# A change to a kernel

A Trainium2 kernel in raw Bass. Each change is traced through the code before it is run; then its result is given, and at the end why.

## The inputs

From the reference program:

~~~python
D_MODEL = 2048
BATCH = 1
SEQ = 512
DEPTH = 2
N_MIXERS = 2
ROPE_THETA = 500000.0
NORM_EPS = 1e-6
BLOCK = 128
POS_OFFSET_MAX = 1024
NEG_INF = -1e30
MLA_HEADS = 16
MLA_Q_RANK = 512
MLA_KV_RANK = 512
MLA_NOPE = 128
MLA_ROPE = 64
MLA_V = 128
MLA_WIDTH = MLA_HEADS * MLA_V
MLA_IN = MLA_Q_RANK + MLA_KV_RANK + MLA_ROPE + MLA_WIDTH
SWA_Q_HEADS = 32
SWA_KV_HEADS = 4
SWA_GROUP = SWA_Q_HEADS // SWA_KV_HEADS
SWA_HEAD_DIM = 64
SWA_WINDOW = 128
SWA_ROPE_DIM = SWA_HEAD_DIM // 4
SWA_WIDTH = SWA_Q_HEADS * SWA_HEAD_DIM
SWA_KV_WIDTH = SWA_KV_HEADS * SWA_HEAD_DIM
SWA_IN = SWA_WIDTH + 2 * SWA_KV_WIDTH + SWA_WIDTH
N_MLA = (DEPTH + 1) // 2
N_SWA = DEPTH // 2
DEPTH_2 = 1
CHUNK = 64
D_MIX = D_MODEL
SB_WIDTH = D_MIX // 2
LRU_WIDTH = D_MIX - SB_WIDTH
SB_HEAD_DIM = 128
SB_HEADS = SB_WIDTH // SB_HEAD_DIM
LRU_BLOCKS = 8
LRU_BLOCK_DIM = LRU_WIDTH // LRU_BLOCKS
CONV_WIDTH = 4
LRU_C = 8.0
Q_BLOCK = 128
EPS = 1e-6
D_IN = 4 * SB_WIDTH + 2 * LRU_WIDTH
def setup_inputs(seed=0):
    out = dict(first_inputs(seed))
    for name, value in second_inputs(seed + 1).items():
        if name != "x":
            out[name + "_2"] = value
    return out
def setup_inputs(seed=0):
    import zlib
    import numpy as np
    out = dict(_drawn_inputs(seed))
    spreads = {}
    factors = {'layer_norm': 3.785,
     'mla_q_norm': 8.0,
     'mla_kv_norm': 7.579,
     'swa_sinks': 6.419,
     'norm_gain_2': 5.326,
     'q_norm_gain_2': 8.0,
     'k_norm_gain_2': 8.0,
     'conv_b_2': 9.647,
     'lru_b_a_2': 64.0,
     'lru_b_x_2': 64.0}
    for name, (base, spread) in spreads.items():
        noise = np.random.default_rng([zlib.crc32(name.encode()), seed]).standard_normal(out[name].shape)
        drawn = base * np.exp(spread * noise) if base else spread * noise
        out[name] = __import__('jax').numpy.asarray(drawn.astype(out[name].dtype))
    for name, factor in factors.items():
        out[name] = (out[name] * factor).astype(out[name].dtype)
    return out
~~~

## The kernel

This version passes the check below. Parts that the changes do not touch are left out, as marked.

~~~python
from contextlib import ExitStack
import numpy as np
import concourse.bass as bass
from concourse import mybir
from concourse.alu_op_type import AluOpType as ALU
F32 = mybir.dt.float32
F32R = mybir.dt.float32r
I32 = mybir.dt.int32
ACT = mybir.ActivationFunctionType
AX = mybir.AxisListType
P = 128
S = 512
D = 2048
KC = D // P
NB = S // P
EPS = 1e-6
NEG = -1e30
THETA = 500000.0
H1, R1, NOPE, ROPE1, V1 = 16, 512, 128, 64, 128
RC = R1 // P
C_KROPE, C_GATE1 = 2 * R1, 2 * R1 + ROPE1
SCALE1 = float(NOPE + ROPE1) ** -0.5
H2, KV2, HD2, ROPE2 = 32, 4, 64, 16
PAIRS = H2 // 2
PAIRS_PER_KV = PAIRS // KV2
C_K2, C_V2, C_GATE2 = H2 * HD2, H2 * HD2 + KV2 * HD2, H2 * HD2 + 2 * KV2 * HD2
SCALE2 = float(HD2) ** -0.5
H3, HD3, CONV = 8, 128, 4
SCALE3 = float(HD3) ** -0.5
LRU_C = 8.0
RAW, SPLIT, PIECES = 2, 8, 4
PIECE = 512
Q32 = 32
QUADS = P // Q32
SYNC_BANDS, SCALAR_BANDS = ((0, 1), (2, 3))
GATHER = 2 * 7 * P
SLOTS = 10 * Q32
SLOT_OF = [0, 4, 7, 9]
PAIR_SLOTS = 2 * 7 * Q32
TURN_PIECES = ((0, 0, 2), (0, 2, 2), (1, 1, 1), (1, 2, 2), (2, 2, 2), (3, 3, 1))
PHASES = {"load": (1, 0, 0), "in": (1, 1, 9), "mla": (H1 + 1, H1, 2), "out1": (KC // 2 - 1, KC // 2, 2),
          "angles2": (1, 0, 0), "norm2": (1, 0, 0), "kv": (1, 1, 4), "swa": (PAIRS + 1, PAIRS, 2),
          "out2": (KC // 2 - 1, KC // 2, 2), "norm3": (1, 0, 0), "stick": (H3 + 1, H3, 6),
          "out3": (KC // 2, KC // 2, 2)}
CONST = {}
PARAM = {}
def columns(table, sizes):
    at = 0
    for name, n in sizes:
        table[name] = slice(at, at + n)
        at += n
    return at
NCONST = columns(CONST, [("ident", P), ("ones", P), ("freq", 2), ("eps", 1), ("one", 1), ("fold", P), ("turns", 1), ("phase", 1), ("turns2", 2), ("phase2", 2), ("causal", P),
                         ("dup", 2 * P), ("rotdup", 2 * P), ("band", 3 * 2 * P), ("strict", P),
                         ("strict01", P)])
NSCON = CONST["band"].stop - CONST["dup"].start
NCON = CONST["causal"].stop
NPARAM = columns(PARAM, [("g1", KC), ("g2", KC), ("gf", KC), ("g3", KC), ("gq", RC), ("gkv", RC), ("gq3", 1),
                         ("gk3", 1), ("conv_w", CONV * H3), ("conv_b", H3), ("b_a", H3), ("b_x", H3), ("lam", H3)])
LAYERS = 3
OUTPUTS = ("out1", "out2", "out3")
LAST = KC // 2 - 1
BEFORE = {1: ("mla", H1, 0), 2: ("swa", PAIRS, 1), 3: ("stick", H3, 5)}
EARLY = 6
Y_GPSIMD = {1: range(0, 8), 2: range(4, 8), 3: range(0, 12)}
Y_WHOLE_GPSIMD = range(8, 10)
X_GROUPS = [(0, 1), (1, 2), (2, 4), (4, 8), (8, 12), (12, 16)]
STICK_TILES = [4, 5, 0, 1, 2, 3]
STEPS = {
    "load": {
        "A": ("hi0 hi1 hi2 hi3 hi4 hi5 hi6 hi7 hi8 hi9 hi10 hi11 hi12 hi13 hi14 hi15 sq0 sq1 sq2 sq3 sq4 sq5 sq6 "
              "sq7 sq8 sq9 sq10 sq11 sq12 sq13 sq14 sq15").split(),
        "V": ("zeros lo0 lo1 lo2 lo3 lo4 lo5 lo6 lo7 lo8 lo9 lo10 lo11 lo12 lo13 lo14 lo15 pos sum1 sum2 sum3 sum4 "
              "sum5 sum6 sum7 sum8 sum9 sum10 sum11 sum12 sum13 sum14 sum15").split(),
        "G": "zero".split(),
    },
# ... lines 77 to 85 stand in the diff
        "T": "s3 s2 s1 s0 t3 t2 t1 t0 values pv".split(),
        "A": "exp3 exp2 exp1 exp0 pt_hi3 pt_hi2 pt_hi1 pt_hi0 tanh turned_hi0 turned_hi1 qa_hi qb_hi v_hi0 v_hi1 v_hi2 v_hi3 kn_hi qn_hi".split(),
        "V": ("mask3 top3 minus3 mask2 top2 mask1 top1 mask0 top0 minus inv3 norm3 inv0 norm2 norm1 norm0 turned pt_lo3 "
              "pt_lo2 pt_lo1 pt_lo0 gate v_lo0 v_lo1 v_lo2 v_lo3 q_cos q_sin0 q_sin1 q_sin2 q_sin3 qr kn_ev qa_lo "
              "qb_lo kn_lo qn_lo y silu").split(),
        "G": "turned_lo0 turned_lo1".split(),
    },
    "out1": {
        "A": "sq0 sq1".split(),
        "V": "x0 x1".split(),
        "G": "sum0 sum1".split(),
    },
    "angles2": {
        "B": "cos sin".split(),
        "W": "pos sinks a00 a01 a02 a03 a04 a05 a06 a07 r0 a10 a11 a12 a13 a14 a15 a16 a17 r1".split(),
    },
    "norm2": {
        "A": "hi0 hi1 hi2 hi3 hi4 hi5 hi6 hi7 hi8 hi9 hi10 hi11 sq0 hi12 hi13 hi14 hi15 sq1".split(),
        "V": "lo0 lo1 lo2 lo3 lo4 lo5 lo6 lo7 lo8 lo9 lo10 lo11 x0 x1 lo12 lo13 lo14 lo15".split(),
        "G": "sum0 sum1".split(),
    },
    "kv": {
        "T": "norm dup0 dup1 dup2 dup3 rstd_tok v0 v1".split(),
        "A": "sum_hi root dup k_hi0 k_hi1 kd_hi0 kd_hi1 kd_hi2 kd_hi3 v_hi0 v_hi1".split(),
        "V": ("sum_lo rstd ev0 k_lo0 ev1 k_lo1 ev2 k_sin0 k_cos0 kr0 kd_lo0 k_sin1 k_cos1 kr1 kd_lo1 k_sin2 k_cos2 kr2 "
              "kd_lo2 k_sin3 k_cos3 kr3 kd_lo3 ev3 scale v_lo0 v_lo1").split(),
    },
    "swa": {
        "T": "s00 s01 s10 s11 pv_prev0 pv_prev1 t00 t01 t10 t11 pv0 pv1".split(),
        "A": ("exp00 exp01 exp02 exp03 sink0 exp10 exp11 exp12 exp13 sink1 norm0 norm1 tanh low_prev0 low_prev1 q_hi0 q_hi1 "
              "turned_hi pt_hi00 pt_hi01 pt_hi10 pt_hi11 y_low0 y_low1").split(),
        "V": ("gate ready0 minus00 minus01 ready1 minus10 minus11 sum0 inv0 lo_prev sum1 inv1 turned q_cos q_turn q_sin qr "
              "end_sum00 end_sum01 end_sum10 end_sum11 q_lo0 q_lo1 sum_prev00 sum_prev01 sum_prev10 sum_prev11 y_prev silu pt_lo00 pt_lo01 pt_lo10 pt_lo11 "
              "y_sum00 y_sum01 y_sum10 y_sum11 y").split(),
        "G": "sink keys pair".split(),
    },
    "out2": {
        "A": "sq0 sq_f0 sq1 sq_f1".split(),
        "V": "x0 x1".split(),
        "G": "sum0 sum_f0 sum1 sum_f1".split(),
    },
    "norm3": {
        "T": "norm norm_b".split(),
        "A": ("hi0 hi1 hi2 hi3 hi4 hi5 hi6 hi7 hi8 hi9 hi10 hi11 sq0 sq_f0 hi12 hi13 hi14 hi15 sq1 sq_f1 sum_hi "
              "sum_hi_b root root_b abs exp").split(),
        "V": ("gains lo0 lo1 lo2 lo3 lo4 lo5 lo6 lo7 lo8 lo9 lo10 lo11 x0 x1 lo12 lo13 lo14 lo15 sum_lo sum_lo_b rstd mean_a mean_b "
              "rstd_a rstd_b rate0 rate1 rate2 rate3 rate4 rate5 rate6 rate7 rate8 rate9 rate10 rate11 rate12 "
              "rate13 rate14 rate15 rate16 rate17 rate18 rate19 rate20 rate21 rate22").split(),
        "G": "sum0 sum_f0 sum1 sum_f1".split(),
    },
    "stick": {
        "T": "z3 z2 z1 z0 t3 t2 t1 t0 lru pv q_norm k_norm vt".split(),
        "A": ("tanh_s abs3 exp3 abs2 exp2 abs1 exp1 abs0 exp0 ln3 ln2 ln1 ln0 v_hi weights3 tanh_e weights2 pt_hi3_e "
              "pt_hi2_e weights1 weights0 xc_hi w_hi pt_hi3 pt_hi2 pt_hi1 pt_hi0 tanh_l turned_hi tanh_r tanh_i q_sq q_sq_hi "
              "a tanh_a m q_root q_hi k_sq k_sq_hi k_root k_hi v_hi_e").split(),
        "V": ("gate silu_s sp3 seen3 after3 log_w3 masked3 sp2 seen2 after2 log_w2 masked2 sp1 seen1 after1 log_w1 "
              "masked1 sp0 seen0 after0 log_w0 masked0 v_lo pt_lo3_e pt_lo2_e xl_ev conv0 conv1 conv2 conv3 turned xc_lo w_lo "
              "pt_lo3 pt_lo2 pt_lo1 pt_lo0 silu_e gl_ev silu_l turned_lo log_a q_ev y q_sq_lo a2 m2 ix u h y_lru q_rms qn "
              "k_ev q_lo k_sq_lo v_ev k_rms kn k_lo v_turned v_lo_e").split(),
    },
    "out3": {
        "V": "old0 x0 old1 x1".split(),
    },
}
ENGINES = "TAVGBW"
class Steps:
    def __init__(self, table):
        self.table = table
        self.base = {}
        total = {e: 0 for e in ENGINES}
# ... lines 156 to 160 left out
        engine, name = step.split(".")
# ... lines 162 to 165 left out
        self.eng, self.me, self.sems, self.steps = eng, me, sems, steps
# ... lines 167 to 172 left out
    def at(self, step, body=None, phase=None):
        return (self.sems[step[0]],
                self.steps.value(phase or self.name, step, self.i if body is None else body))
# ... lines 176 to 185 left out
    at, found = 0, []
# ... lines 187 to 194 left out
        at = 0
# ... lines 196 to 200 left out
        self.per, self.at = PHASES[phase][2], at + k
# ... lines 202 to 280 left out
def build(nc, x, positions, sinks, params, consts, w, out):
# ... lines 282 to 285 left out
    with ExitStack() as ctx:
# ... lines 287 to 310 left out
        with ExitStack() as scope:
            c_hi, c_lo = sb("c_hi", [P, 2 * RC, S], F32R, scope), sb("c_lo", [P, 2 * RC, S], F32R, scope)
# ... lines 313 to 315 left out
            kr_hi, kr_lo = sb("kr_hi", [P, S], F32R, scope), sb("kr_lo", [P, S], F32R, scope)
# ... lines 317 to 319 left out
            kn_hi, kn_lo = sb("kn_hi", [P, S], F32R, scope), sb("kn_lo", [P, S], F32R, scope)
# ... lines 321 to 326 left out
            scaled_table, acc_q, acc_kv = prob[:, 0:S], acc, prob[:, S:2 * S]
            c_raw = y_out
            top, minus, total, inv = (sb(n, [P, NB], F32, scope) for n in ("top", "minus", "total", "inv"))
            q_scale, root_tok, rstd_tok = sb("q_scale", [P, NB], F32, scope), sb("root_tok", [P, 2 * NB], F32, scope), sb("rstd_tok", [P, 2 * NB], F32, scope)
# ... lines 331 to 334 left out
            k_sum, k_low, kt_hi, kt_lo = angle, early_b[0:ROPE1, :], q_stack_a, qn_lo
# ... lines 336 to 409 left out
        def up_parts(tile):
            r = raw[:, tile.slot, :]
            if tile.odd:
                return (r[:, 0:RC * NOPE].rearrange("p (c n) -> p c n", c=RC),
                        r[:, RC * NOPE:4 * RC * NOPE].rearrange("p (c n) -> p c n", c=RC))
            return (r[:, 0:2 * RC * P].rearrange("p (c n) -> p c n", c=RC),
                    r[:, 2 * RC * P:3 * RC * P].rearrange("p (c n) -> p c n", c=RC))
# ... lines 417 to 464 left out
        def split(buf, tile, p):
            n = 2 * V1 if tile.phase == "mla" and tile.k == 1 and tile.odd and p in VALUES else P
            return buf[:, tile.piece_slot(p), :].rearrange("p (c n) -> p c n", n=n)
# ... lines 468 to 486 left out
        def stacked(tile, p):
            return tile.phase == "in" and tile.k == KROPE
# ... lines 489 to 497 left out
        def multiply(q, tile, p, psum, a_hi, a_lo, chunk, start, stop, before=lambda chunk: None,
                     chunks=range(PIECE // P), counted=1):
# ... lines 500 to 510 left out
        def multiply_tile(q, tile, psum, before=lambda chunk: None):
# ... lines 512 to 515 left out
        def copy_hi(q, out, in_, step, scale=1.0, rest=False):
            q.eng.activation(out, in_, ACT.Copy if isinstance(scale, float) else ACT.Identity,
                             scale=scale).then_inc(*q.did(step, rest))
        def sub_lo(q, out, in_, hi_part, step):
            q.eng.tensor_tensor(out, in_, hi_part.bitcast(F32), ALU.subtract).then_inc(*q.did(step))
# ... lines 521 to 527 left out
        def loop(eng, a, b, step=1):
# ... lines 529 to 539 left out
            q = Program(eng, "S", sems, steps)
# ... lines 541 to 584 left out
        def load_y(q, n, part):
            attention, units, last = BEFORE[n]
            stores = sum(BEFORE[m][1] - 1 for m in range(1, n)) + (4 * part + 4 if n < 3 and part < 3 else units - 1)
# ... lines 588 to 709 left out
        def load_A(q):
# ... lines 711 to 713 left out
            def x_hi(chunks):
                for j in chunks:
                    x_arrived(q, j)
                    copy_hi(q, act_hi[:, j, :], xT[:, j, :], f"hi{j}", g("g1", j))
            q.eng.wait_ge(*q.at("G.zero"))
# ... lines 719 to 732 left out
        def load_V(q):
# ... lines 734 to 739 left out
            q.eng.memset(kn_hi[:, :].bitcast(F32), 0.0).then_inc(*q.did("zeros"))
# ... lines 741 to 755 left out
        def sum_V(q, j):
# ... lines 757 to 759 left out
            if j > 1:
                q.eng.wait_ge(*q.at(f"V.sum{j - 1}"))
            q.eng.tensor_tensor(acc[:, :], xT[:, 0, :] if j == 1 else acc[:, :], xT[:, j, :],
                                ALU.add).then_inc(*q.did(f"sum{j}"))
        def angles_V(q, psum, freq, cos_arg, sin_arg, tmp):
            for n, arg in enumerate((cos_arg, sin_arg)):
                angle_V(q, n, psum, freq, arg, tmp, c("turns2", n), c("phase2", n))
        def angle_V(q, n, psum, freq, arg, tmp, turns, phase):
            two_pi = 2 * np.pi
            c1 = 6.28125
            c2 = float(np.float32(np.round((two_pi - c1) * 2 ** 20) / 2 ** 20))
            c3 = two_pi - c1 - c2
            magic = 1.5 * 2 ** 23
            q.eng.tensor_scalar(arg, psum, freq, 1 / two_pi, ALU.mult, ALU.mult).then_inc(*q.did(f"a{n}0"))
            q.eng.wait_ge(*q.at(f"{q.me}.a{n}0"))
            q.eng.tensor_scalar(tmp, arg, turns, magic, ALU.add, ALU.add).then_inc(*q.did(f"a{n}1"))
            q.eng.wait_ge(*q.at(f"{q.me}.a{n}1"))
            q.eng.tensor_scalar(tmp, tmp, -magic, None, ALU.add).then_inc(*q.did(f"a{n}2"))
            q.eng.wait_ge(*q.at(f"{q.me}.a{n}2"))
            q.eng.tensor_scalar(arg, psum, freq, None, ALU.mult).then_inc(*q.did(f"a{n}3"))
            q.eng.wait_ge(*q.at(f"{q.me}.a{n}3"))
            q.eng.scalar_tensor_tensor(arg, tmp, -c1, arg, ALU.mult, ALU.add).then_inc(*q.did(f"a{n}4"))
            q.eng.wait_ge(*q.at(f"{q.me}.a{n}4"))
            q.eng.scalar_tensor_tensor(arg, tmp, -c2, arg, ALU.mult, ALU.add).then_inc(*q.did(f"a{n}5"))
            q.eng.wait_ge(*q.at(f"{q.me}.a{n}5"))
            q.eng.scalar_tensor_tensor(arg, tmp, -c3, arg, ALU.mult, ALU.add).then_inc(*q.did(f"a{n}6"))
            q.eng.wait_ge(*q.at(f"{q.me}.a{n}6"))
            q.eng.tensor_scalar(arg, arg, phase, 3.14159250, ALU.add, ALU.min).then_inc(*q.did(f"a{n}7"))
            q.eng.wait_ge(*q.at(f"{q.me}.a{n}7"))
            q.eng.tensor_scalar(arg, arg, -3.14159250, None, ALU.max).then_inc(*q.did(f"r{n}"))
            q.eng.wait_ge(*q.at(f"{q.me}.r{n}"))
        def load_G(q):
            q.body("load", 0)
            q.eng.memset(acc[:, 0:1], 0.0).then_inc(*q.did("zero"))
        def sum_G(q, j, first, into, source):
            q.eng.wait_ge(*q.at(source))
            s = square[:, j % 2, :]
            if not first:
                q.eng.wait_ge(*q.at(f"G.sum{j - 1}"))
                q.eng.tensor_tensor(into, into, s, ALU.add).then_inc(*q.did(f"sum{j}"))
            else:
                q.eng.tensor_copy(into, s).then_inc(*q.did(f"sum{j}"))
        KROPE = 2 * RC
        IN_BANK = [pp[0], pp[1], ps[0], ps[1], ps[2], po, pp[1], ps[0], ps[1]]
        WARM = 10
        def in_T(q):
            q.body("in", 0)
            def first_gate(p):
                multiply(q, Tile("mla", 0, 0), p, pp[0], act_hi, act_lo, 4 * p, p == 0, p == PIECES - 1)
            q.eng.wait_ge(*q.at("V.zeros", phase="load", body=0))
            for _ in range(WARM):
                q.eng.matmul(pt[0][:, :], kn_hi[:, 0:P], kn_hi[:, :], start=True, stop=True)
            for m in range(2 * PIECES):
                p, k = divmod(m, 2)
                multiply(q, Tile("in", 0, k), p, pp[k], act_hi, act_lo, 4 * p, p == 0, p == PIECES - 1,
                         (lambda ch: q.eng.wait_ge(*q.at(f"V.lo{ch}", phase="load", body=0))) if k == 0 else lambda ch: None)
            for k in range(2, KROPE + 1):
                if k >= 6:
                    q.eng.wait_ge(*q.at(f"V.ev{k - 5}"))
                if k < KROPE:
                    multiply_tile(q, Tile("in", 0, k), IN_BANK[k])
                else:
                    for p in range(PIECES):
                        multiply_stacked(q, Tile("in", 0, k), p, IN_BANK[k], act_hi, act_lo, 4 * p, p == 0, p == PIECES - 1)
                if k == 3:
                    q.eng.wait_ge(*q.at("A.ones"))
                    q.eng.wait_ge(*q.at("V.sum_lo"))
                    column_sums(q, pt[1], (kn_hi[:, :], kn_lo[:, :])).then_inc(*q.did("norm"))
            def norm_of_tokens(sums, at):
                for b in range(NB):
                    m = q.eng.matmul(ps[2][:, at + b:at + b + 1], sums[:, b * P:(b + 1) * P], c("ones")[:, 0:1], start=True, stop=True)
# ... lines 831 to 839 stand in the diff
            norm_of_tokens(acc_kv, NB).then_inc(*q.did("norm_tok"))
            first_gate(3)
        def rms_A(q, psum, width, source, step, out):
            q.eng.wait_ge(*q.at(source))
            q.eng.activation(out, psum[:, :], ACT.Sqrt, bias=c("eps", 0), scale=1.0 / width).then_inc(*q.did(step))
        def in_A(q):
            q.body("in", 0)
            for p in range(PIECES):
                hi(q, Tile("in", 0, 4), p)
            q.eng.wait_ge(*q.at(f"V.sum{KC - 1}", phase="load"))
            copy_hi(q, ones_r, c("ones"), "ones")
            copy_hi(q, kn_hi[:, :], acc[:, :], "sum_hi")
            rms_A(q, pt[1], D, "T.norm", "root", root[:, :])
            for k in range(KROPE + 1):
                nxt = Tile("in", 0, k + 5) if k < KROPE - 4 else Tile("mla", 0, 0) if k == KROPE - 4 else None
                if nxt:
                    for p in range(PIECES):
                        hi(q, nxt, p)
                if k == KROPE:
                    multiplied(q, Tile("in", 0, k))
                    q.eng.activation(k_low, IN_BANK[k][ROPE1:P, :], ACT.Copy).then_inc(*q.did("k_low"))
# ... lines 861 to 866 stand in the diff
                    if k >= 2:
                        q.eng.wait_ge(*q.at(f"G.sum{k - 2}"))
                    q.eng.activation(square[:, k % 2, :], c_raw[:, k % 2, :], ACT.Square).then_inc(*q.did(f"sq{k}"))
                if k == 2:
                    q.eng.wait_ge(*q.at("V.r0"))
                    q.eng.activation(rope_table[:, :], angle[:, :], ACT.Sin).then_inc(*q.did("table"))
                    q.eng.wait_ge(*q.at("A.table"))
                    q.eng.activation(rope_sin[0:ROPE1, :], rope_table[ROPE1:P, :], ACT.Copy)
                    q.eng.activation(rope_sin[ROPE1:P, :], rope_table[ROPE1:P, :], ACT.Copy).then_inc(*q.did("rope_sin"))
                if k == 4:
                    q.eng.wait_ge(*q.at("V.scaled"))
# ... lines 878 to 885 stand in the diff
            q.eng.wait_ge(*q.at("T.norm_tok"))
            q.eng.activation(root_tok[:, :], ps[2][:, 0:2 * NB], ACT.Sqrt, bias=c("eps", 0), scale=1.0 / R1).then_inc(*q.did("root_tok"))
            q.eng.activation(top[:, 0:1], c("one", 0), ACT.Tanh)
        def in_V(q):
            q.body("in", 0)
            for p in range(PIECES):
                lo(q, Tile("in", 0, 4), p)
            q.eng.wait_ge(*q.at("A.sum_hi"))
            sub_lo(q, kn_lo[:, :], acc[:, :], kn_hi[:, :], "sum_lo")
            q.eng.wait_ge(*q.at("A.root"))
            q.eng.reciprocal(rstd[:, :], root[:, :]).then_inc(*q.did("rstd"))
            q.eng.wait_ge(*q.at("V.rstd"))
            for k in range(KROPE + 1):
                nxt = Tile("in", 0, k + 5) if k < KROPE - 4 else Tile("mla", 0, 0) if k == KROPE - 4 else None
                if nxt and k:
                    for p in range(PIECES):
                        lo(q, nxt, p)
                multiplied(q, Tile("in", 0, k))
                if k in (2, 3, 4, 5, 6, 7):
                    q.eng.wait_ge(*q.at(f"A.sq{k - 2}"))
                if k == KROPE:
                    q.eng.wait_ge(*q.at("A.k_low"))
                    q.eng.tensor_tensor(k_sum[0:ROPE1, :], IN_BANK[k][0:ROPE1, :], k_low, ALU.add).then_inc(*q.did("k_sum0"))
                    q.eng.tensor_tensor(k_sum[ROPE1:P, :], IN_BANK[k][0:ROPE1, :], k_low, ALU.add).then_inc(*q.did("k_sum1"))
                    q.eng.wait_ge(*q.at("V.k_sum1"))
                    q.eng.tensor_tensor(k_sum[:, :], k_sum[:, :], scaled_table, ALU.mult).then_inc(*q.did(f"ev{k}"))
                else:
                    q.eng.tensor_tensor(c_raw[:, k % 2, :], IN_BANK[k][:, :], rstd[:, :], ALU.mult).then_inc(*q.did(f"ev{k}"))
                if k < KROPE:
                    q.eng.wait_ge(*q.at(f"A.hi{k}"))
                    gain = g("gq", k) if k < RC else g("gkv", k - RC)
                    q.eng.scalar_tensor_tensor(c_lo[:, k, :], c_raw[:, k % 2, :], gain,
                                                        c_hi[:, k, :].bitcast(F32), ALU.mult, ALU.subtract).then_inc(*q.did(f"lo{k}"))
                if k == 0:
                    for p in range(PIECES):
                        lo(q, nxt, p)
                if k == 1:
                    angle_V(q, 0, pos_f, c("freq", 0), angle[:, :], root[:, :], c("turns", 0), c("phase", 0))
                if k == 3:
                    q.eng.wait_ge(*q.at("A.table"))
                    q.eng.tensor_tensor(scaled_table, rope_table[:, :], rstd[:, :], ALU.mult).then_inc(*q.did("scaled"))
                if k == 0:
# ... lines 928 to 937 stand in the diff
            q.eng.reciprocal(rstd_kv[:, :], root[:, :]).then_inc(*q.did("rkv"))
            q.eng.wait_ge(*q.at("A.kr_hi"))
            sub_lo(q, kr_lo[:, :], pt[1][:, :], kr_hi[:, :], "kr_lo")
            q.eng.wait_ge(*q.at("A.root_tok"))
            q.eng.reciprocal(rstd_tok[:, :], root_tok[:, :]).then_inc(*q.did("rstd_tok"))
            q.eng.wait_ge(*q.at("V.rstd_tok"))
            q.eng.tensor_scalar(q_scale[:, :], rstd_tok[:, 0:NB], SCALE1, None, ALU.mult).then_inc(*q.did("scale"))
        def in_G(q):
            q.body("in", 0)
            q.eng.wait_ge(*q.at("T.norm"))
            for k in range(KROPE):
                into = acc_q[:, :] if k < RC else acc_kv
                if k == RC:
                    q.eng.wait_ge(*q.at(f"G.sum{k - 1}"))
                sum_G(q, k, k % RC == 0, into, f"A.sq{k}")
        OFF = [b * (b + 1) // 2 * P for b in range(NB)]
        SCORE = [ps[0][:, 0:256], ps[0][:, 256:512], ps[1][:, 0:384], ps[2][:, 0:512]]
        PT_BANK = [pt[1][:, 2 * P:], pt[1], pt[0], pt[1]]
        def query_block(pT, b):
            if b == 0:
                return pT[:, 0:P].rearrange("p (j n) -> p j n", j=1)
            return pT[:, P:P + NB * PT_STEP].rearrange("p (j n) -> p j n", n=PT_STEP)[:, 0:b + 1, (b - 1) * P:b * P]
        def blocks_of(weights, j, first, n):
            at = OFF[first]
            step = OFF[first + 1] - at if n > 1 else P
            rows = weights[:, at:at + n * step] if n > 1 else weights[:, at + j * P:at + (j + 1) * P]
            rows = rows.rearrange("p (b n) -> p b n", b=n)
            cols = rows[:, :, j * P:(j + 1) * P] if n > 1 else rows
            return cols.rearrange("p b (g n) -> p b g n", n=Q32)
        def turn_blocks(q, weights, step):
            for j, first, n in TURN_PIECES:
                slot = SLOT_OF[j] + first - j
                out_ = turned[:, 0:QUADS * SLOTS].rearrange("p (g n) -> p g n", g=QUADS)[:, :, slot * Q32:(slot + n) * Q32]
                m = q.eng.transpose(out_.rearrange("p g (b n) -> p b g n", n=Q32), blocks_of(weights, j, first, n))
            m.then_inc(*q.did(step))
        def gather_dmas(q, run, bands, landed=s_turned):
            for half in range(2):
                for a in (2 * half, 2 * half + 1):
                    for k in bands:
                        q.eng.dma_start(gathered[k * Q32:(k + 1) * Q32, a * run:(a + 1) * run],
                                        turned[a * Q32:(a + 1) * Q32, k * run:(k + 1) * run]).then_inc(landed[half], 16)
        def half_of(tile, half):
            return tile[:, 2 * half * SLOTS:2 * (half + 1) * SLOTS]
        def keys_of(pT, j):
            quads = pT[:, 0:QUADS * SLOTS].rearrange("p (a n) -> p a n", a=QUADS)
            return quads[:, :, SLOT_OF[j] * Q32:(SLOT_OF[j] + NB - j) * Q32]
        def queries_of(bank, j):
            return bank[:, :].rearrange("p (a n) -> p a n", a=QUADS)[:, :, j * Q32:P]
        def token_order(quads):
            return quads.rearrange("p (a b n) -> p b a n", a=QUADS, n=Q32)
        def as_tokens(tokens):
            return tokens.rearrange("p (b a n) -> p b a n", a=QUADS, n=Q32)
        def values_of(i_odd):
            return slice(V1, 2 * V1) if i_odd else slice(0, V1)
        def mla_T(q, i, proj, attn, odd):
            q.body("mla", i)
            gate_tile, up = Tile("mla", i, 0), Tile("mla", i, 1, odd)
            def gate_piece(p, chunks=range(PIECE // P)):
                if proj:
                    multiply(q, gate_tile, p, pp[0], act_hi, act_lo, 4 * p, p == 0, p == PIECES - 1, chunks=chunks)
            def up_piece(kind, psum):
                multiply(q, up, up_piece_of(up, kind), psum, c_hi, c_lo, RC if kind == KN else 0, True, True)
            def values():
                q.eng.wait_ge(s_lo, up.count(VALUES[-1]))
                for b in range(NB):
                    o = ps[b // 2][:, b % 2 * 2 * V1:(b % 2 + 1) * 2 * V1]
                    t_ = slice(b * P, (b + 1) * P)
                    for p in VALUES:
                        for n in range(2):
                            s, cols, ch = up.piece_slot(p), slice(n * 2 * V1, (n + 1) * 2 * V1), RC + 2 * p + n
                            last = products(q, o, (c_hi[:, ch, t_], c_lo[:, ch, t_]), (w_hi[:, s, cols], w_lo[:, s, cols]),
                                            ch == RC, ch == 2 * RC - 1)
# ... lines 1010 to 1019 left out
            if attn:
                q_stack = q_stack_a if odd else q_stack_b
                q.eng.wait_ge(*q.at("V.qb_lo" if odd else "V.kn_ev", i - 1))
                for b in reversed(range(NB)):
                    n = (b + 1) * P
                    t_ = slice(b * P, (b + 1) * P)
                    q.eng.matmul(SCORE[b][:, 0:n], q_stack[:, t_], kr_hi[:, 0:n], start=True, stop=False)
                    q.eng.matmul(SCORE[b][:, 0:n], q_stack[:, t_], kr_lo[:, 0:n], start=False, stop=False)
                    if b == NB - 1:
                        q.eng.wait_ge(*q.at("V.qn_lo", i - 1))
                    m = products(q, SCORE[b][:, 0:n], (qn_hi[:, t_], qn_lo[:, t_]), (kn_hi[:, 0:n], kn_lo[:, 0:n]), False, True)
# ... lines 1031 to 1068 left out
            if attn:
                if odd:
                    q.eng.wait_ge(*q.at("V.v_lo3"))
                q.eng.wait_ge(*q.at("G.turned_lo1" if proj else "V.pt_lo0"))
# ... lines 1073 to 1084 left out
            else:
                q.eng.wait_ge(*q.at("A.root_tok", phase="in", body=0))
# ... lines 1087 to 1089 left out
        def mla_A(q, i, proj, attn, nxt, odd):
# ... lines 1091 to 1102 left out
            if attn:
                for b in reversed(range(NB)):
# ... lines 1105 to 1108 left out
                    q.eng.activation(prob[:, OFF[b]:OFF[b] + w_], SCORE[b][:, 0:w_], ACT.Exp,
                                              bias=minus[:, b:b + 1], scale=q_scale[:, b:b + 1],
# ... lines 1111 to 1115 left out
            def turned_hi(b):
                if not proj:
                    q.eng.wait_ge(*q.at(f"T.t{b if b > 1 else 0}"))
                    copy_hi(q, query_block(pT_hi, b),
# ... lines 1120 to 1133 left out
            if proj:
                q.eng.wait_ge(*q.at("V.gate"))
                q.eng.activation(th[:, :], gate, ACT.Tanh, scale=0.5).then_inc(*q.did("tanh"))
            if proj and attn:
                for half in range(2):
                    q.eng.wait_ge(s_turned[half], lin(0, 8 * QUADS * QUADS, i))
                    copy_hi(q, half_of(pT_hi, half), half_of(gathered, half), f"turned_hi{half}")
            if proj and odd:
                for b in range(NB):
# ... lines 1143 to 1146 left out
                    copy_hi(q, v_hi[:, b, :], ps[b // 2][:, b % 2 * 2 * V1:(b % 2 + 1) * 2 * V1], f"v_hi{b}",
                            rstd_tok[:, NB + b:NB + b + 1])
            elif proj:
                q.eng.wait_ge(*q.at("V.qr"))
                copy_hi(q, q_stack_a[0:ROPE1, :], qr[0:ROPE1, :], "qa_hi")
                copy_hi(q, q_stack_b[ROPE1:P, :], qr[ROPE1:P, :], "qb_hi")
            if proj:
                q.eng.wait_ge(*q.at("V.kn_ev"))
                copy_hi(q, kn_hi[:, :], kn, "kn_hi")
                multiplied(q, up, up_piece_of(up, QN))
                copy_hi(q, qn_hi[:, :], (pp[0] if odd else ps[1])[:, :], "qn_hi")
        def mla_G(q, i, proj, attn, odd):
            q.body("mla", i)
            if proj and attn:
                for half in range(2):
                    q.eng.wait_ge(*q.at(f"A.turned_hi{half}"))
                    sub_lo(q, half_of(pT_lo, half), half_of(gathered, half), half_of(pT_hi, half), f"turned_lo{half}")
        def mla_V(q, i, proj, attn, nxt, odd):
# ... lines 1165 to 1204 left out
            def turned_lo(b):
                if not proj:
                    q.eng.wait_ge(*q.at(f"A.pt_hi{b if b > 1 else 0}"))
                    sub_lo(q, query_block(pT_lo, b), PT_BANK[b][:, 0:(b + 1) * P].rearrange("p (j n) -> p j n", n=P),
# ... lines 1209 to 1222 left out
            if proj and odd:
                for b in range(NB):
                    if b % 2 == 0:
                        q.eng.wait_ge(*q.at(f"A.v_hi{b + 1}"))
                    q.eng.scalar_tensor_tensor(v_lo[:, b, :], ps[b // 2][:, b % 2 * 2 * V1:(b % 2 + 1) * 2 * V1],
                                               rstd_tok[:, NB + b:NB + b + 1], v_hi[:, b, :].bitcast(F32),
# ... lines 1229 to 1239 left out
            if proj:
# ... lines 1241 to 1244 left out
                if not odd:
                    q.eng.wait_ge(*q.at("A.qa_hi"))
                    sub_lo(q, q_stack_a[ROPE1:P, :], qr[0:ROPE1, :], q_stack_a[0:ROPE1, :], "qa_lo")
                    q.eng.wait_ge(*q.at("A.qb_hi"))
                    sub_lo(q, q_stack_b[0:ROPE1, :], qr[ROPE1:P, :], q_stack_b[ROPE1:P, :], "qb_lo")
                q.eng.wait_ge(*q.at("A.kn_hi"))
                sub_lo(q, kn_lo[:, :], kn, kn_hi[:, :], "kn_lo")
                q.eng.wait_ge(*q.at("A.qn_hi"))
                sub_lo(q, qn_lo[:, :], (pp[0] if odd else ps[1])[:, :], qn_hi[:, :], "qn_lo")
# ... lines 1254 to 1266 left out
        def pipelined(q, body, phase, after, lookahead=True):
# ... lines 1268 to 1322 left out
        def y_split(q, n, j):
            before = sum(len(Y_GPSIMD[m]) for m in range(1, n))
# ... lines 1325 to 1336 left out
        def by_turns(q, phase, i, before, a=0):
# ... lines 1338 to 1378 left out
        def squares_A(q, n, i, k):
# ... lines 1380 to 1382 left out
            if not (isinstance(i, int) and i == 0):
                step = f"G.sum{'_f' * (n == 2)}{k}"
                q.eng.wait_ge(*(q.at(step, i - 1) if last else q.at(step, LAST - 1, f"out{n}")))
            q.eng.activation(square[:, k, :], src, ACT.Square).then_inc(*q.did(f"sq{k}"))
            if n == 2:
                q.eng.activation(square_f[:, k, :], src, ACT.Square,
                                 scale=par[:, bass.ds(PARAM["gf"].start + i * 2 + k, 1)]).then_inc(*q.did(f"sq_f{k}"))
# ... lines 1390 to 1439 left out
        def squares_G(q, n, i):
            last = not isinstance(i, int) or i < LAST
            for k in range(2):
                for f, into, src in (("", acc[:, :], square), ("_f", acc_b, square_f))[:n]:
                    q.eng.wait_ge(*q.at(f"A.sq{f}{k}"))
                    if isinstance(i, int) and i == 0 and k == 0:
                        q.eng.tensor_copy(into, src[:, k, :]).then_inc(*q.did(f"sum{f}0"))
                    else:
                        if k:
                            q.eng.wait_ge(*q.at(f"G.sum{f}0"))
                        else:
                            q.eng.wait_ge(*(q.at(f"G.sum{f}1", i - 1) if last else q.at(f"G.sum{f}1", LAST - 1, f"out{n}")))
                        q.eng.tensor_tensor(into, into, src[:, k, :], ALU.add).then_inc(*q.did(f"sum{f}{k}"))
# ... lines 1453 to 1456 left out
        def last_unit_A(q, n, after):
            def chunks(part):
                q.eng.wait_ge(s_used, Tile(f"out{n}", LAST, 1).used(part))
                for j in range(4 * part, 4 * part + 4):
# ... lines 1461 to 1464 left out
                    copy_hi(q, act_hi[:, j, :], xT[:, j, :], f"hi{j}", gain(n, j))
# ... lines 1466 to 1504 left out
        def kv_T(q):
# ... lines 1506 to 1532 left out
            m.then_inc(*q.did("rstd_tok"))
# ... lines 1534 to 1542 left out
        def kv_A(q):
            q.body("kv", 0)
            for p in range(PIECES):
                hi(q, Tile("kv", 0, 1), p)
                if p == 0:
                    q.eng.wait_ge(*q.at("G.sum1", phase="norm2", body=0))
                    copy_hi(q, s_q_a[:, :], acc[:, :], "sum_hi")
# ... lines 1550 to 1556 left out
            copy_hi(q, s_q_a[:, :], s_q[:, :], "k_hi0")
# ... lines 1558 to 1560 left out
            copy_hi(q, s_pT_hi[:, 0:S], s_prob[:, 0, 0:S], "k_hi1")
            for n in range(4):
                q.eng.wait_ge(*q.at(f"V.kr{n}"))
                copy_hi(q, s_k_hi[:, n, :], s_gate if n % 2 else s_spin, f"kd_hi{n}")
            for p in range(PIECES):
                hi(q, Tile("swa", 0, 0), p)
            for t_ in range(2):
                q.eng.wait_ge(*q.at(f"T.v{t_}"))
                copy_hi(q, s_v_hi[:, :, t_ * P:(t_ + 1) * P], ps[t_][:, :].rearrange("p (b n) -> p b n", n=P), f"v_hi{t_}")
        def kv_V(q):
            q.body("kv", 0)
            for p in range(PIECES):
                lo(q, Tile("kv", 0, 1), p)
                if p == 0:
                    q.eng.wait_ge(*q.at("A.sum_hi"))
                    sub_lo(q, s_q_b[:, :], acc[:, :], s_q_a[:, :], "sum_lo")
# ... lines 1577 to 1584 left out
            sub_lo(q, s_q_b[:, :], s_q[:, :], s_q_a[:, :], "k_lo0")
# ... lines 1586 to 1588 left out
            sub_lo(q, s_pT_lo[:, 0:S], s_prob[:, 0, 0:S], s_pT_hi[:, 0:S], "k_lo1")
# ... lines 1590 to 1594 left out
            for n in range(4):
# ... lines 1596 to 1607 left out
                sub_lo(q, s_k_lo[:, n, :], dst, s_k_hi[:, n, :], f"kd_lo{n}")
# ... lines 1609 to 1612 left out
            q.eng.wait_ge(*q.at("T.rstd_tok"))
            q.eng.tensor_scalar(s_q_scale[:, :], ps[2][:, :].rearrange("p (b n) -> p b n", n=P)[:, :, 0],
                                         -SCALE2, None, ALU.mult).then_inc(*q.did("scale"))
            for t_ in range(2):
                q.eng.wait_ge(*q.at(f"A.v_hi{t_}"))
                cols = slice(t_ * P, (t_ + 1) * P)
                sub_lo(q, s_v_lo[:, :, cols], ps[t_][:, :].rearrange("p (b n) -> p b n", n=P), s_v_hi[:, :, cols], f"v_lo{t_}")
# ... lines 1620 to 1642 left out
        def swa_T(q, i, proj, attn):
# ... lines 1644 to 1670 left out
            def pv_prev():
# ... lines 1672 to 1674 left out
                q.eng.wait_ge(*q.at("G.pair", i - 1))
# ... lines 1676 to 1684 left out
            def pv():
                if not proj or ends:
                    q.eng.wait_ge(*q.at("V.pt_lo11"))
                    q.eng.wait_ge(*q.at("G.pair", i))
# ... lines 1689 to 1698 left out
            if attn:
                q.eng.wait_ge(*q.at("V.q_lo1", i - 1))
                q.eng.wait_ge(*q.at("G.keys", i - 1))
# ... lines 1702 to 1740 left out
        def swa_A(q, i, proj, attn, nxt):
# ... lines 1742 to 1749 left out
            def weights(h, half):
                if attn:
                    q.eng.wait_ge(*q.at(f"V.minus{h}{half}"))
                    for b in (2 * half, 2 * half + 1):
                        q.eng.activation(s_prob[:, h, b * 2 * P:(b + 1) * 2 * P],
                                                  BANKS[h][half][:, b % 2 * 2 * P:(b % 2 + 1) * 2 * P], ACT.Exp,
                                                  bias=s_minus[:, h, b:b + 1], scale=-1.0,
# ... lines 1757 to 1764 left out
            def normalise(h):
                if attn:
                    q.eng.wait_ge(*q.at(f"V.inv{h}"))
                    for b in range(NB):
                        pr = s_prob[:, h, b * 2 * P:(b + 1) * 2 * P]
                        m = q.eng.activation(pr, pr, ACT.Identity, scale=s_inv[:, h, b:b + 1])
# ... lines 1771 to 1775 left out
            def gathered_hi():
                if attn and proj and not ends:
                    for half in range(2):
                        q.eng.wait_ge(s_turned[half], lin(8 * QUADS * QUADS * (H1 - 1), 8 * QUADS * QUADS, i))
                    copy_hi(q, s_pT_hi[:, :], gathered[:, :], "turned_hi", rest=True)
            def turned_hi(h, half):
                if not proj or ends:
                    q.eng.wait_ge(*q.at(f"T.t{h}{half}"))
                    copy_hi(q, turned_blocks(s_pT_hi, h, half), TURNED[h][half][:, half * P:], f"pt_hi{h}{half}")
# ... lines 1785 to 1803 left out
            if attn:
                q.eng.wait_ge(*q.at("V.gate"))
                q.eng.activation(s_th[:, :], s_gate, ACT.Tanh, scale=0.5).then_inc(*q.did("tanh"))
# ... lines 1807 to 1812 left out
            if proj:
                q.eng.wait_ge(*q.at("V.qr"))
                copy_hi(q, s_q_a[0:HD2, :], s_q[0:HD2, :], "q_hi0")
                copy_hi(q, s_q_b[HD2:P, :], s_q[HD2:P, :], "q_hi1", rest=not attn)
# ... lines 1817 to 1835 left out
        def swa_V(q, i, proj, attn, nxt):
# ... lines 1837 to 1845 left out
            def maxima(h, half):
                if attn:
                    if half == 0:
                        q.eng.wait_ge(*q.at(f"T.s{h}1"))
                        if h == 0:
                            q.eng.wait_ge(*q.at("G.sink", i))
# ... lines 1852 to 1859 left out
            def inverse(h):
                if attn:
                    q.eng.wait_ge(*q.at(f"A.sink{h}"))
                    q.eng.tensor_tensor(s_total[:, h, :], s_total[:, h, :], s_sinkexp[:, h, :], ALU.add).then_inc(*q.did(f"sum{h}"))
                    q.eng.wait_ge(*q.at(f"V.sum{h}"))
                    q.eng.reciprocal(s_inv[:, h, :], s_total[:, h, :]).then_inc(*q.did(f"inv{h}"))
            def turned_lo(h, half):
                if not proj or ends:
                    q.eng.wait_ge(*q.at(f"A.pt_hi{h}{half}"))
                    sub_lo(q, turned_blocks(s_pT_lo, h, half), TURNED[h][half][:, half * P:], turned_blocks(s_pT_hi, h, half),
# ... lines 1870 to 1895 left out
            if prev:
                q.eng.wait_ge(*q.at("A.turned_hi", i - 1))
                sub_lo(q, s_pT_lo[:, :], gathered[:, :], s_pT_hi[:, :], "lo_prev")
# ... lines 1899 to 1927 left out
            if proj:
                q.eng.wait_ge(*q.at("A.q_hi0"))
                sub_lo(q, s_q_a[HD2:P, :], s_q[0:HD2, :], s_q_a[0:HD2, :], "q_lo0")
# ... lines 1931 to 2014 left out
        def norm3_A(q):
# ... lines 2016 to 2018 left out
            for p in range(PIECES):
                hi(q, Tile("stick", 0, GL), p)
                if p == 1:
                    q.eng.wait_ge(*q.at("G.sum1"))
                    copy_hi(q, sums_hi[:, 0:S], acc[:, :], "sum_hi")
            q.eng.wait_ge(*q.at("G.sum_f1"))
            copy_hi(q, sums_hi[:, S:2 * S], acc_b, "sum_hi_b")
# ... lines 2026 to 2029 left out
            q.eng.activation(root[:, :], rstd[:, :], ACT.Sqrt, bias=c("eps", 0), scale=1.0 / D).then_inc(*q.did("root_b"))
# ... lines 2031 to 2033 left out
            q.eng.activation(d_t[:, :], d_t[:, :], ACT.Exp, scale=-1.0).then_inc(*q.did("exp"))
        def norm3_V(q):
# ... lines 2036 to 2038 left out
            for p in range(PIECES):
                lo(q, Tile("stick", 0, GL), p)
                if p == 1:
                    q.eng.wait_ge(*q.at("A.sum_hi"))
                    sub_lo(q, sums_lo[:, 0:S], acc[:, :], sums_hi[:, 0:S], "sum_lo")
            q.eng.wait_ge(*q.at("A.sum_hi_b"))
            sub_lo(q, sums_lo[:, S:2 * S], acc_b, sums_hi[:, S:2 * S], "sum_lo_b")
# ... lines 2046 to 2193 left out
        def stick_A(q, i, proj, attn, nxt):
# ... lines 2195 to 2201 left out
            def turned_hi(b, step=None):
                if not proj:
                    q.eng.wait_ge(*q.at(f"T.t{b if b > 1 else 0}"))
                    copy_hi(q, query_block(d_pT_hi, b), turned_bank(b, proj)[:, 0:(b + 1) * P].rearrange("p (j n) -> p j n", n=P),
                            step or f"pt_hi{b}")
            def rms(psum, source, step, out):
                q.eng.wait_ge(*q.at(source))
                q.eng.activation(out, psum[:, :], ACT.Sqrt, bias=c("eps", 0), scale=1.0 / HD3).then_inc(*q.did(step))
            def exp_table():
                q.eng.activation(d_t[:, 0:1], c("one", 0), ACT.Exp)
            def tanh_s(step):
                q.eng.wait_ge(*q.at("V.gate"))
                q.eng.activation(d_th[:, :], d_gate, ACT.Tanh, scale=0.5).then_inc(*q.did(step))
# ... lines 2215 to 2217 left out
            if attn:
# ... lines 2219 to 2221 left out
                for b in reversed(range(NB)):
                    q.eng.wait_ge(*q.at(f"T.z{b if b > 1 else 0}"))
                    q.eng.activation(d_abs[:, blocks[b]], SCORE[b][:, 0:(b + 1) * P], ACT.Abs).then_inc(*q.did(f"abs{b}"))
                    if not proj:
                        q.eng.wait_ge(*q.at(f"A.abs{b}"))
                        q.eng.activation(d_abs[:, blocks[b]], d_abs[:, blocks[b]], ACT.Exp, scale=-1.0).then_inc(*q.did(f"exp{b}"))
                if proj:
                    q.eng.wait_ge(*q.at("A.abs0"))
                    q.eng.activation(d_abs[:, :], d_abs[:, :], ACT.Exp, scale=-1.0).then_inc(*q.did("exp0"))
# ... lines 2231 to 2244 left out
            if attn:
                if proj:
                    for half in range(2):
                        q.eng.wait_ge(s_values[half], lin(0, 8 * 16, i))
                    copy_hi(q, value_blocks(d_v_hi), gathered_values(), "v_hi")
# ... lines 2250 to 2261 left out
            if proj:
                q.eng.wait_ge(*q.at("V.conv3"))
                copy_hi(q, d_xc_hi[:, :], d_xc[:, :], "xc_hi")
                q.eng.wait_ge(s_lru, lin(32, 32, i))
                copy_hi(q, d_w_hi[:, :, :], d_w[:, :, :], "w_hi")
# ... lines 2267 to 2277 left out
            if proj:
                q.eng.wait_ge(*q.at("V.gl_ev"))
                q.eng.activation(d_thl[:, :], d_gl[:, :], ACT.Tanh, scale=0.5).then_inc(*q.did("tanh_l"))
                if attn:
                    for half in range(2):
                        q.eng.wait_ge(s_turned[half], lin(8 * QUADS * QUADS * (H1 + PAIRS - 3), 8 * QUADS * QUADS, i))
                    copy_hi(q, d_pT_hi[:, 0:QUADS * SLOTS], gathered[:, 0:QUADS * SLOTS], "turned_hi", scale=0.5)
                q.eng.wait_ge(*q.at("T.lru"))
                q.eng.activation(d_r[:, :], ps[0][:, :], ACT.Tanh, bias=d_half_a[:, bass.ds(i, 1)], scale=0.5).then_inc(*q.did("tanh_r"))
                q.eng.activation(d_i[:, :], ps[1][:, :], ACT.Tanh, bias=d_half_x[:, bass.ds(i, 1)], scale=0.5).then_inc(*q.did("tanh_i"))
            hi_(V3, 0, 1)
            if proj:
# ... lines 2290 to 2294 left out
                copy_hi(q, d_q_hi[:, :], d_sq, "q_sq_hi")
                q.eng.wait_ge(*q.at("V.log_a"))
                q.eng.activation(d_a[:, :], d_r[:, :], ACT.Exp).then_inc(*q.did("a"))
                q.eng.activation(d_thl[:, :], d_r[:, :], ACT.Tanh, scale=-1.0).then_inc(*q.did("tanh_a"))
# ... lines 2299 to 2301 left out
            if proj:
                rms(pt[0], "T.q_norm", "q_root", d_th[:, :])
                q.eng.wait_ge(*q.at("V.qn"))
                copy_hi(q, d_q_hi[:, :], d_q[:, :], "q_hi")
            hi_(GS, 0, 1)
            if proj:
# ... lines 2308 to 2311 left out
                copy_hi(q, d_k_hi[:, :], d_sq, "k_sq_hi")
            hi_(GS, 2, 3)
            hi_(6, 0, 1, 2, 3)
            if proj:
# ... lines 2316 to 2320 left out
                copy_hi(q, d_k_hi[:, :], d_k[:, :], "k_hi", rest=not ends)
                if ends:
                    q.eng.wait_ge(*q.at("T.vt"))
                    copy_hi(q, d_v_hi[:, :], pt[0][:, :], "v_hi_e")
        def stick_V(q, i, proj, attn, nxt):
# ... lines 2326 to 2333 left out
            def turned_lo(b):
                if not proj:
                    moved = "_e" if b > 1 and not proj else ""
                    q.eng.wait_ge(*q.at(f"A.pt_hi{b if b > 1 else 0}{moved}"))
                    sub_lo(q, query_block(d_pT_lo, b), turned_bank(b, proj)[:, 0:(b + 1) * P].rearrange("p (j n) -> p j n", n=P),
# ... lines 2339 to 2409 left out
            if proj:
                q.eng.wait_ge(*q.at("A.xc_hi"))
                sub_lo(q, d_xc_lo[:, :], d_xc[:, :], d_xc_hi[:, :], "xc_lo")
                q.eng.wait_ge(*q.at("A.w_hi"))
                sub_lo(q, d_w_lo[:, :, :], d_w[:, :, :], d_w_hi[:, :, :], "w_lo")
# ... lines 2415 to 2452 left out
            if proj:
                q.eng.wait_ge(*q.at("A.q_sq_hi"))
                sub_lo(q, d_q_lo[:, :], d_sq, d_q_hi[:, :], "q_sq_lo")
# ... lines 2456 to 2473 left out
            if proj:
# ... lines 2475 to 2482 left out
                sub_lo(q, d_q_lo[:, :], d_q[:, :], d_q_hi[:, :], "q_lo")
            lo_(GS, 0, 1)
            if proj:
                q.eng.wait_ge(*q.at("A.k_sq_hi"))
                sub_lo(q, d_k_lo[:, :], d_sq, d_k_hi[:, :], "k_sq_lo")
# ... lines 2488 to 2492 left out
            if proj:
# ... lines 2494 to 2498 left out
                sub_lo(q, d_k_lo[:, :], d_k[:, :], d_k_hi[:, :], "k_lo")
                if isinstance(i, int) and i == H3 - 1:
                    q.eng.wait_ge(*q.at("A.v_hi_e"))
                    sub_lo(q, d_v_lo[:, :], pt[0][:, :], d_v_hi[:, :], "v_lo_e")
# ... lines 2503 to 2525 left out
            q = Program(eng, "A", sems, steps)
# ... lines 2527 to 2542 left out
            q = Program(eng, "V", sems, steps)
# ... lines 2544 to 2558 left out
        def _(eng):
            q = Program(eng, "G", sems, steps)
# ... lines 2561 to 2606 left out
~~~

## The check

Each version is built for the chip and then run in the instruction-level simulator with its race detector on. The run must end, and the outputs must be finite and agree with the reference within bounds. A version can fail by a data race, a semaphore race, a deadlock, NaN or inf, wrong values, a read of memory that it has not written, or a refusal by the build. The simulator fills memory that was never written with NaN and refuses most reads of bytes that still belong to an earlier tile.

## Change 1, to the kernel above

~~~diff
--- before.py
+++ after.py
@@ -77,9 +77,9 @@
     "in": {
         "T": "norm norms fold norm_tok".split(),
         "A": ("ones sum_hi root hi0 sq0 hi1 sq1 hi2 sq2 table rope_sin hi3 sq3 hi4 sq4 rope_cos hi5 sq5 hi6 sq6 hi7 sq7 k_low "
-              "kt_hi kv_hi root_kv kr_hi root_tok").split(),
+              "kv_hi kt_hi root_kv kr_hi root_tok").split(),
         "V": ("sum_lo rstd ev0 lo0 z1 z2 ev1 lo1 a00 a01 a02 a03 a04 a05 a06 a07 r0 ev2 lo2 ev3 lo3 scaled ev4 lo4 ev5 lo5 "
-              "ev6 lo6 ev7 lo7 k_sum0 k_sum1 ev8 kt_lo kv_lo rkv kr_lo rstd_tok scale").split(),
+              "ev6 lo6 ev7 lo7 k_sum0 k_sum1 ev8 kv_lo kt_lo rkv kr_lo rstd_tok scale").split(),
         "G": "sum0 sum1 sum2 sum3 sum4 sum5 sum6 sum7".split(),
     },
     "mla": {
@@ -831,9 +831,12 @@
                 return m
             first_gate(0)
             first_gate(1)
+            q.eng.wait_ge(*q.at(f"G.sum{RC - 1}"))
+            q.eng.wait_ge(*q.at("V.ev5"))
+            norm_of_tokens(acc_q, 0)
             q.eng.wait_ge(*q.at("V.kv_lo"))
             column_sums(q, po, (kn_hi[:, :], kn_lo[:, :])).then_inc(*q.did("norms"))
-            norm_of_tokens(acc_q, 0)
+            q.eng.wait_ge(*q.at("V.kt_lo"))
             q.eng.matmul(pt[1][:, :], fold_hi[:, :], kt_hi[:, :], start=True, stop=False)
             q.eng.matmul(pt[1][:, :], fold_hi[:, :], kt_lo[:, :], start=False, stop=True).then_inc(*q.did("fold"))
             first_gate(2)
@@ -861,6 +864,8 @@
                     q.eng.activation(fold_hi[:, :], c("fold"), ACT.Copy)
                     for p in range(Tile("mla", 0, 1).pieces):
                         hi(q, Tile("mla", 0, 1), p)
+                    q.eng.wait_ge(*q.at(f"G.sum{KROPE - 1}"))
+                    copy_hi(q, kn_hi[:, :], acc_kv, "kv_hi")
                 q.eng.wait_ge(*q.at(f"V.ev{k}"))
                 if k < KROPE:
                     copy_hi(q, c_hi[:, k, :], c_raw[:, k % 2, :], f"hi{k}", g("gq", k) if k < RC else g("gkv", k - RC))
@@ -878,8 +883,6 @@
                     q.eng.wait_ge(*q.at("A.rope_sin"))
                     q.eng.activation(rope_table[ROPE1:P, :], rope_table[0:ROPE1, :], ACT.Copy).then_inc(*q.did("rope_cos"))
             copy_hi(q, kt_hi[:, :], k_sum[:, :], "kt_hi")
-            q.eng.wait_ge(*q.at(f"G.sum{KROPE - 1}"))
-            copy_hi(q, kn_hi[:, :], acc_kv, "kv_hi")
             rms_A(q, po, R1, "T.norms", "root_kv", root[:, :])
             q.eng.wait_ge(*q.at("T.fold"))
             copy_hi(q, kr_hi[:, :], pt[1][:, :], "kr_hi")
@@ -928,10 +931,10 @@
                     hidden = slice(PT_STEP * 3 + 2 * P, PT_STEP * 3 + 3 * P)
                     q.eng.memset(pT_hi[:, hidden].bitcast(F32), 0.0).then_inc(*q.did("z1"))
                     q.eng.memset(pT_lo[:, hidden].bitcast(F32), 0.0).then_inc(*q.did("z2"))
+            q.eng.wait_ge(*q.at("A.kv_hi"))
+            sub_lo(q, kn_lo[:, :], acc_kv, kn_hi[:, :], "kv_lo")
             q.eng.wait_ge(*q.at("A.kt_hi"))
             sub_lo(q, kt_lo[:, :], k_sum[:, :], kt_hi[:, :], "kt_lo")
-            q.eng.wait_ge(*q.at("A.kv_hi"))
-            sub_lo(q, kn_lo[:, :], acc_kv, kn_hi[:, :], "kv_lo")
             for p in range(Tile("mla", 0, 1).pieces):
                 lo(q, Tile("mla", 0, 1), p)
             q.eng.wait_ge(*q.at("A.root_kv"))
~~~

### Trace

1. The hunks in order.
   - Step tables: in "in".A `kv_hi` now precedes `kt_hi`; in "in".V `kv_lo` precedes `kt_lo`. Both lists keep their lengths.
   - in_T: new waits on `G.sum3` and `V.ev5`. `norm_of_tokens(acc_q, 0)` (ps[2] columns 0 to 3) moves ahead of `column_sums` (po). A new wait on `V.kt_lo` precedes the fold matmuls (pt[1]).
   - in_A: the `G.sum7` wait and the `kn_hi` copy move into the k == 8 branch, before the wait on `V.ev8`.
   - in_A: the old copy after `kt_hi` goes, with its wait.
   - in_V: the `kv_lo` pair now comes before the `kt_lo` pair.

2. Do the tables match issue order? A at k = 7 does hi7 and sq7. At k = 8 it does `k_low`, the uncounted fold copy, the weight splits, then `kv_hi`. The `if k < KROPE` body is skipped, and `kt_hi` follows the loop: k_low, kv_hi, kt_hi, root_kv, as listed. V at k = 8 does k_sum0, k_sum1, ev8, then kv_lo, kt_lo, rkv, as listed. Counts after the swapped pair are unchanged.

3. Can A's earlier wait on `G.sum7` form a cycle? `sum_G` for k = 7 waits for `A.sq7` and `G.sum6`. `A.sq7` was issued in A's previous trip, so G needs nothing that A issues later. V's `ev8` needs `A.k_low`, which stands before the new wait. The weight splits stood before the moved copy already. No cycle arises here.

4. Is `kn_hi` free when `kv_hi` overwrites it earlier? Its readers are the warm matmuls, V's `sum_lo`, and the column sums ending in `T.norm`. T waits for `V.sum_lo` before `T.norm`, and A waits for `T.norm` in `rms_A(..., "root", ...)` before the loop. The warm matmuls precede on T, and the Trainium skill's TensorE page states that matmuls complete in program order. All readers are finished. The source `acc_kv` is `prob[:, S:2*S]`, complete at `G.sum7`; `scaled_table` is `prob[:, 0:S]`, a disjoint slice.

5. V's `kv_lo` writes `kn_lo`, whose old reader was also finished at `T.norm`. It waits for `A.kv_hi`, which carries `G.sum7`, so both inputs are ready. `kt_lo` still waits for `A.kt_hi`; A reached that after `V.ev8`, so `k_sum` was complete.

6. Does the early token norm read a finished `acc_q`? `acc_q` is `acc`. G adds k = 0 to 3 into it, each later sum waiting for the previous one, and moves to `acc_kv` at k = 4. `RC - 1` is 3, so `G.sum3` closes the last write. `c("ones")` is a constant already used by the same matmul, and its operand types are unchanged.

7. Is ps[2] free that early? `IN_BANK[4]` is ps[2]; tiles 5, 6, 7 and 8 use po, pp[1], ps[0] and ps[1]. T's own wait at k = 8 reaches only `V.ev3`, so without more, V's `ev4` could still read ps[2]. The added `V.ev5` threshold counts the increments of all earlier V steps, including `ev4`. A's square and hi copies read `c_raw`, not the bank. That closes both overwrite and bank collision. `V.ev5` and `G.sum3` depend on tiles T has already multiplied, so T cannot block their producers.

8. Could the bank-wide bit clear damage the sums? Each of the four token matmuls has `start=True, stop=True` into its own column and none accumulates later. Clearing bits leaves data, as the Trainium skill's PSUM page says. The later `acc_kv` sums use columns 4 to 7, issued by the same engine. A reads columns 0 to 7 only after `T.norm_tok`, issued after both groups.

9. What did the old `V.kv_lo` wait carry? Previously it also covered `kt_lo` and `kt_hi`. Now it covers `ev8`, `kv_hi` and `G.sum7`. The column sums need just `kn_hi`, `kn_lo`, `ones_r` (A.ones) and free po (tile 5, read by `ev5`): covered. The fold matmuls get `V.kt_lo`, which implies `A.kt_hi` and, earlier on A with that increment behind it, the fold copy. pt[1] was read by `A.root`, long before.

10. `norm_of_tokens(acc_kv, NB)` relies on `G.sum7`, carried by `V.kv_lo` through `A.kv_hi`. `rms_A(po, ...)` writes `root` after `T.norms`; V's use of `root` as a temporary ended at `V.r0`, which A awaited at k = 2. `kr_hi` still waits for `T.fold`. T reaches norms after kv_lo, and fold after kt_lo; A issues `kt_hi` before waiting for `T.norms`, so that chain ends.

11. The riskiest new access is the early write of ps[2], and `q.eng.wait_ge(*q.at("V.ev5"))` closes it. The moved `kn_hi` write is closed by `T.norm`. The values computed are the same. The forecast is a pass; the remaining doubt lies in lines left out, such as the aliases of `fold_hi`.

Verdict before the run: it passes the check (chance of passing: 93 in 100).

### Result

The version passed the check. It also gave the right result on a Trainium2 chip.

## Why change 1 passed

A near version failed with a data race:

~~~text
PsumBankConflict: PSUM bank conflict (core 0): PE WRITE(ps2) and the earlier DVE READ(ps2) both use PSUM bank 4, partitions 0-31, and nothing orders them: the earlier instruction is DVE instruction #96 and engine PE is only synchronized with DVE instructions through #93.
Prior Instruction I-8283 : DVE TensorTensor wait:S[scalar_steps]>=41 out=[dt.float32@y_out_set:[[1024, 128], [1, 512]]] in=[dt.float32@ps2_set:[[512, 128], [1, 512]], dt.float32@rstd_set:[[512, 128], [1, 512]]] op=AluOpType.mult  update:S[vector_steps]++1
[cut]
~~~

From that version to this one:

~~~diff
--- before.py
+++ after.py
@@ -833,4 +833,5 @@
             first_gate(1)
             q.eng.wait_ge(*q.at(f"G.sum{RC - 1}"))
+            q.eng.wait_ge(*q.at("V.ev5"))
             norm_of_tokens(acc_q, 0)
             q.eng.wait_ge(*q.at("V.kv_lo"))
~~~

The easiest place to break was the moved `norm_of_tokens(acc_q, 0)`, which writes ps[2]. That bank is `IN_BANK[4]`, and V reads it for `ev4`. T's last wait on a V step in the tile loop, at k = 8, is `V.ev{k - 5}`, so `V.ev3`. `G.sum3` orders only `acc_q`, since `sum3` follows `A.sq3` and not `ev4`. The line `q.eng.wait_ge(*q.at("V.ev5"))` closes the gap: its count includes the increment of `ev4`.

The near version differs only by that line. Its message names a PE write of ps2 against DVE instruction #96, a multiply from ps2 and rstd into y_out that waits for 41 on scalar_steps. Load's 32 A steps plus the nine from `ones` to `sq2` make 41, the `A.sq2` wait at k = 4, so #96 is `ev4`. PE was synchronized through #93, three instructions earlier. That is not `ev3`: between `ev3` and `ev4` V issues `lo3`, `scaled` and, at k = 4, the four `lo` splits of `Tile("mla", 0, 0)`. With one instruction per split, #92 to #95 are those splits and #93 is the second one, a piece that `first_gate(1)` multiplies, so T had got past `ev3` but not to `ev4`.

Before the change, the wait on `V.kv_lo` stood before this write and covered `ev4` too. The rule comes from the message, and the Trainium skill's PSUM page also states it: two engines on one bank and quadrant need an order. On a chip such an overlap raises a collision error. The near version on a chip: not run.

The trace in hindsight. The forecast was right. Step 7 decided it: it found that T's wait at k = 8 reaches only `V.ev3`, and that the `V.ev5` count covers `ev4`. The near version's message confirms that `ev4` was not covered without the line, and the pass bears out that the line covers it. Step 7 did not mention the weight splits between `ev3` and `ev4`, which T's order does partly reach; they do not change its conclusion. Step 6 rightly kept the `acc_q` order apart from the bank order. Recounted: `RC - 1` = 3, the banks of tiles 5 to 8, and columns 0 to 3 and 4 to 7. Step 11's doubt about the aliases of `fold_hi` rested on left-out lines; the simulator pass settles it for the checker, and the chip run gave the right result.

To carry over. When a matmul group is moved ahead of a wait, check which earlier reader of its PSUM bank that wait also covered, and count whether the waits left before the new place reach that reader; a wait for the operand's producer need not.
